# A change to a kernel

A Trainium2 kernel in Tile. Each change is traced through the code before it is run; then its result is given, and at the end why.

## The inputs

From the reference program:

~~~python
D_MODEL = 1024
BATCH = 1
SEQ = 256
DEPTH = 2
CTX_LEN = 256
GRID_W = 64
EPS = 1e-6
NEG = -1e30
LB_FLOOR = 1e-30
ML_HEADS = 4
ML_HD = 96
ML_W = ML_HEADS * ML_HD
ML_CHUNK = 64
M_INIT = -1e30
HG_HEADS = 4
HG_DV = 64
HG_DK = 128
HG_W = HG_HEADS * HG_DV
HG_FW = HG_HEADS * HG_DK
HG_CHUNK = 32
DA_HEADS = 4
DA_HD = 48
DA_VD = 2 * DA_HD
DA_W = DA_HEADS * DA_VD
Q_BLOCK = 128
ROPE_BASE = 10000.0
D_MIX = ML_W + HG_W + DA_W
D_FF = ((8 * D_MODEL + 3 * 256 - 1) // (3 * 256)) * 256
IN_SIZES = (ML_W, ML_W, ML_W, ML_W, 2 * ML_HEADS, 2 * ML_HEADS,
            HG_FW, 2 * HG_FW, HG_W, HG_W,
            2 * DA_HEADS * DA_HD, 2 * DA_HEADS * DA_HD, DA_W)
D_IN = sum(IN_SIZES)
kernel_name = 'hybrid_mlstm_hgrn2_diffattn_dit_block'
_drawn_inputs = setup_inputs
def setup_inputs(seed: int = 0) -> dict:
    key = jax.random.key(seed)
    ks = jax.random.split(key, 24)
    f32 = jnp.float32
    L = DEPTH
    D = D_MODEL
    def nrm(k, shape, s):
        return s * jax.random.normal(k, shape, f32)
    return {
        'x': nrm(ks[0], (BATCH, SEQ, D), 1.0),
        'c': nrm(ks[1], (BATCH, D), 1.0),
        'ctx': nrm(ks[2], (BATCH, CTX_LEN, D), 1.0),
        'c_ctx': nrm(ks[3], (D,), 1.0),
        'w_ada': nrm(ks[4], (L, D, 6 * D), 0.5 * D ** -0.5),
        'b_ada': nrm(ks[5], (L, 6 * D), 0.02),
        'g_pre_mix': 1.0 + nrm(ks[6], (L, D), 0.1),
        'g_post_mix': 1.0 + nrm(ks[7], (L, D), 0.1),
        'g_pre_ffn': 1.0 + nrm(ks[8], (L, D), 0.1),
        'g_post_ffn': 1.0 + nrm(ks[9], (L, D), 0.1),
        'w_in': nrm(ks[10], (L, D, D_IN), D ** -0.5),
        'b_in': nrm(ks[11], (L, D_IN), 0.02),
        'w_out': nrm(ks[12], (L, D_MIX, D), D_MIX ** -0.5),
        'ml_f_bias': jnp.linspace(3.0, 6.0, 2 * ML_HEADS, dtype=f32)[None] + nrm(ks[13], (L, 2 * ML_HEADS), 0.1),
        'ml_norm': 1.0 + nrm(ks[14], (L, ML_W), 0.1),
        'hg_lb': nrm(ks[15], (L, 2 * HG_FW), 1.0),
        'hg_norm': 1.0 + nrm(ks[16], (L, HG_W), 0.1),
        'da_lambda': nrm(ks[17], (L, 4, DA_HD), 0.1),
        'da_norm': 1.0 + nrm(ks[18], (L, DA_VD), 0.1),
        'w_ffn_gate': nrm(ks[19], (L, D, D_FF), D ** -0.5),
        'w_ffn_up': nrm(ks[20], (L, D, D_FF), D ** -0.5),
        'w_ffn_down': nrm(ks[21], (L, D_FF, D), D_FF ** -0.5),
    }
def setup_inputs(seed=0):
    import zlib
    import numpy as np
    out = dict(_drawn_inputs(seed))
    spreads = {}
    factors = {}
    for name, (base, spread) in spreads.items():
        noise = np.random.default_rng([zlib.crc32(name.encode()), seed]).standard_normal(out[name].shape)
        drawn = base * np.exp(spread * noise) if base else spread * noise
        out[name] = jnp.asarray(drawn.astype(out[name].dtype))
    for name, factor in factors.items():
        out[name] = (out[name] * factor).astype(out[name].dtype)
    return out
~~~

## The kernel

This version passes the check below. Parts that the changes do not touch are left out, as marked.

~~~python
import math
from contextlib import ExitStack
import numpy as np
import concourse.bass as bass
import concourse.tile as tile
from concourse import mybir
from concourse.masks import make_identity
from concourse._compat import with_exitstack
F32 = mybir.dt.float32
F32R = mybir.dt.float32r
U8 = mybir.dt.uint8
BF16 = mybir.dt.bfloat16
AF = mybir.ActivationFunctionType
ALU = mybir.AluOpType
AX = mybir.AxisListType
P = 128
D = 1024
KD = D // P
DEPTH = 2
EPS = 1e-6
NEG = -1e30
FLOOR = 1e-30
DFF = 2816
ML_H, ML_D = 4, 96
HG_H, HG_V = 4, 64
DA_H, DA_D, DA_V = 4, 48, 96
GRID_W = 64
O_MLQ, O_MLV, O_MLO, O_MLI = 0, 768, 1152, 1536
O_HGQ, O_HGF, O_HGV = 1552, 2064, 3088
O_DAQ, O_DAV = 3600, 4368
C_U, C_L, C_J, C_COS, C_SIN, C_N = 0, 128, 256, 384, 432, 480
LEVELS = (1, 2, 4, 8, 16, 32, 64)
SMALL = 5
def const_table():
# ... lines 35 to 40 left out
    row = np.repeat(np.arange(n // GRID_W), GRID_W).astype(np.float32)
    col = np.tile(np.arange(GRID_W), n // GRID_W).astype(np.float32)
# ... lines 43 to 49 left out
def mask_table():
    s, t = np.arange(P)[:, None], np.arange(P)[None, :]
    m = [((s % 32) // (2 * lv) == t // (2 * lv)) & ((s % 32) // lv != t // lv) for lv in LEVELS[:SMALL]]
    return np.concatenate([x[:, :32] for x in m], axis=1).astype(np.float32)
def vap(base, off, dims):
    return bass.AP(tensor=base.tensor, offset=base.offset + off,
                   ap=[list(base.ap[0])] + [list(d) for d in dims])
WSP = 2
PK = 7
NPT = 2
NMM = 4
HP1, AHEAD, CHAIN = 20, 2000, 4000
WARM = (7, 0, 10, 0, 2, 4, 6, 3)
NAH = 2
KPOOL = (0, 1, 0, 0, 0, 0, 0)
def lockstep(*gens):
    gens = list(gens)
    while gens:
        for g in list(gens):
            try:
                next(g)
            except StopIteration:
                gens.remove(g)
@with_exitstack
def dit_block(ctx: ExitStack, tc: tile.TileContext, x, c, ctx_in, c_ctx, w_ada, b_ada, g_pre_mix,
# ... lines 75 to 77 left out
    V, S, G, PE, SY = nc.vector, nc.scalar, nc.gpsimd, nc.tensor, nc.sync
    pool = lambda name, bufs=1, **kw: ctx.enter_context(tc.tile_pool(name=name, bufs=bufs, **kw))
# ... lines 80 to 84 left out
    wp = pool("wp")
    sm = pool("sm", 2)
    stg = pool("stg")
    psm = pool("psm", NMM, space=bass.MemoryType.PSUM)
# ... lines 89 to 93 left out
    def nm(s):
        uid[0] += 1
        return f"{s}_{uid[0]}"
    def pst(shape, mm=False):
        if mm:
            return psm.tile(shape, F32, tag="mm", name=nm("mm"))
        return psx.tile(shape, F32, tag="mx", name=nm("mx"))
    r128 = lambda a: a.rearrange("(k p) -> k p", p=P)
    early = ExitStack()
    ep = early.enter_context(tc.tile_pool(name="early", bufs=1, reuse_waits="tile"))
    rowA = ep.tile([40, P], F32, tag="rows", name="rowA")
    aw0 = ep.tile([P, KD, 2, P], F32, tag="aw", name=nm("aw"), bufs=4)
    def load_aw(aw, k, i):
        SY.dma_start(out=aw[:, :, i, :], in_=w_ada[0, :, i * D + k * P:i * D + (k + 1) * P].rearrange("(k p) n -> p k n", p=P))
# ... lines 108 to 112 left out
    R = [None] * 4
    def load_rows():
        for t in range(4):
            R[t] = res.tile([P, D], F32, tag=f"R{t}", name=nm("R"))
            SY.dma_start(out=R[t], in_=(ctx_in if t < 2 else x)[0, (t % 2) * P:(t % 2 + 1) * P, :])
    load_rows()
    ident = const.tile([P, P], F32, tag="ident", name="ident")
    make_identity(nc, ident)
    acc0 = [pst([P, 512], mm=i < NMM) for i in range(4)]
    def warm(n):
        for _ in range(n):
            PE.matmul(acc0[3][:, :P], lhsT=ident, rhs=ident, start=True, stop=True, skip_group_check=True)
    warm(WARM[0])
    with tc.high_priority(offset=AHEAD):
# ... lines 127 to 129 left out
        cc = const.tile([P, 40], F32, tag="cc", name="cc")
        V.tensor_copy(cc, prow[:, 0:40])
        sig = const.tile([P, 16], F32, tag="sig", name="sig")
        S.activation(sig, cc[:, 0:16], AF.Sigmoid)
        csil = const.tile([P, KD, 32], F32, tag="csil", name="csil")
# ... lines 135 to 137 left out
    esel = const.tile([P, 2, 32], F32, tag="esel", name="esel")
# ... lines 139 to 141 left out
    mhalf = const.tile([P, 16], F32, tag="mhalf", name="mhalf")
    V.memset(mhalf, -0.5)
    adaC, ggd = {}, {}
    ADA_COLS = ((0, D), (2 * D,), (3 * D, 4 * D), (5 * D,))
    def ada_group(l, g, place):
# ... lines 147 to 149 left out
        ba = par.tile([P, 512], F32, tag="ba", name=nm("ba"))
# ... lines 151 to 155 left out
        def load(i, k):
            raw = wp.tile([P, D], F32, tag="araw", name=nm("araw"), bufs=2)
            SY.dma_start(out=raw, in_=w_ada[l, k * P:(k + 1) * P, c01[i]:c01[i] + D])
            return raw
        raws = [load(*todo[0])]
        accs = {}
        for n_, (i, k) in enumerate(todo):
            if n_ + 1 < len(todo):
                raws.append(load(*todo[n_ + 1]))
            raw = raws.pop(0)
            if k == 0:
# ... lines 167 to 174 left out
        ps = psa.tile([P, 512], F32, tag="ada", name=nm("ada"))
        for r in kinds:
            for j in range(ns):
                PE.matmul(ps[32 * j:32 * j + 32, :], lhsT=esel[:, r, :], rhs=accs[j // 2][r][:, (j % 2) * 512:(j % 2 + 1) * 512],
                          start=r == 0, stop=r == kinds[-1], skip_group_check=True)
        V.tensor_add(ba[:32 * ns], ps[:32 * ns], ba[:32 * ns])
        if g % 2:
            gp = par.tile([64, 512], F32, tag="gp", name=nm("gp"))
# ... lines 183 to 186 left out
            gd = drp.tile([2, D], F32, tag=f"gd{l}{g}", name=nm("gd"))
# ... lines 188 to 190 left out
        else:
# ... lines 192 to 194 left out
            cm = par.tile([P, 4, 4, 2], F32, tag=f"adaC{g}", name=nm("adaC"))
# ... lines 196 to 200 left out
    def ada_step():
        pace[0] += 1
        if pending and pace[0] % pace[1] == 0:
            try:
                next(pending[0])
            except StopIteration:
                pending.pop(0)
                ada_step_now()
    def ada_step_now():
        if pending:
            try:
                next(pending[0])
            except StopIteration:
                pending.pop(0)
                ada_step_now()
    def ada_flush():
        while pending:
            ada_step_now()
    def wload(srcs, hold=None, eng=None):
        tot = sum(src.shape[1] for src in srcs)
        dims = [P, 4, 256] if tot <= 256 else [P, 2, 512]
        raw = wp.tile(dims, F32, tag="wraw", name=nm("wraw"), bufs=3)
        if hold is not None:
            hi, lo = hold
        else:
            hi = wp.tile(dims, F32R, tag="whi", name=nm("whi"), bufs=2)
            lo = wp.tile(dims, F32R, tag="wlo", name=nm("wlo"), bufs=2)
        n = 0
        for src in srcs:
            nk, w = src.shape[0] // P, src.shape[1]
            SY.dma_start(out=raw[:, :nk, n:n + w], in_=src.rearrange("(k p) n -> p k n", p=P))
            n += w
        with tc.high_priority(offset=AHEAD):
            S.copy(hi[:, :nk, :n], raw[:, :nk, :n])
            (eng or V).tensor_tensor(lo[:, :nk, :n], raw[:, :nk, :n], hi[:, :nk, :n], op=ALU.subtract)
        return hi, lo
    def mm(ps, lhs, rhs, first, last):
        PE.matmul(ps, lhsT=lhs, rhs=rhs, start=first, stop=last, skip_group_check=True)
    def upper(ps, blk, act, t, first):
        hi, _, ks = blk
        for kk, k in enumerate(ks):
            mm(ps, act(0, k, t), hi[:, kk], first and kk == 0, False)
            mm(ps, act(1, k, t), hi[:, kk], False, False)
    def lower(ps, blk, act, t, last):
        _, lo, ks = blk
        for kk, k in enumerate(ks):
            mm(ps, act(0, k, t), lo[:, kk], False, last and k == ks[-1])
    def blocks_of(srcs, holds=None):
        k0 = 0
        for si, pieces in enumerate(srcs):
            nk, n = pieces[0].shape[0] // P, sum(p.shape[-1] for p in pieces)
            hi, lo = wload(pieces, holds and holds[si])
            yield hi[:, :, :n], lo[:, :, :n], range(k0, k0 + nk)
            k0 += nk
    def gemm_tm(srcs, act, tiles, evac, pre=None):
        n = sum(p.shape[-1] for p in srcs[0])
        tiles = list(tiles)
        wide = n > 256
        bank = lambda t: t if wide else t // 2
        banks = {b: pst([P, 512] if wide else [P, 2, 256], mm=True) for b in sorted({bank(t) for t in tiles})}
        dst = lambda t: banks[t][:, :n] if wide else banks[bank(t)][:, t % 2, :n]
        new = lambda t: wide or t - 1 not in tiles or t % 2 == 0
        for si, blk in enumerate(blocks_of(srcs)):
# ... lines 264 to 266 left out
            if wide and end:
                for t in tiles:
                    upper(dst(t), blk, act, t, si == 0)
                    lower(dst(t), blk, act, t, True)
                    evac([t], dst(t))
            else:
# ... lines 273 to 281 left out
    def gemm_bt(cols, act, tiles, evac):
        blks = [list(blocks_of(srcs, holds)) for srcs, holds in cols]
        for t in tiles:
            for ci, bl in enumerate(blks):
                ps = pst([P, 512], mm=True)
                for blk in bl:
                    upper(ps, blk, act, t, blk is bl[0])
                for blk in bl:
                    lower(ps, blk, act, t, blk is bl[-1])
                evac(ci, t, ps)
    def gemm_cm(srcs, t0, t1, evac):
        n = srcs[0][0].shape[-1]
        banks = [pst([P, 512], mm=True) for _ in range(n // P)]
        k0 = 0
        for si, pieces in enumerate(srcs):
            nk = pieces[0].shape[0] // P
            hi, lo = wload(pieces)
            end = si == len(srcs) - 1
            for cb, b in enumerate(banks):
                for kk in range(nk):
                    w = hi[:, kk, cb * P:(cb + 1) * P]
                    mm(b[:, :t1 - t0], w, hT[0][:, k0 + kk, t0:t1], si == 0 and kk == 0, False)
                    mm(b[:, :t1 - t0], w, hT[1][:, k0 + kk, t0:t1], False, False)
            for cb, b in enumerate(banks):
                for kk in range(nk):
                    mm(b[:, :t1 - t0], lo[:, kk, cb * P:(cb + 1) * P], hT[0][:, k0 + kk, t0:t1], False, end and kk == nk - 1)
            k0 += nk
            ada_step()
        for cb, b in enumerate(banks):
            evac(cb, b[:, :t1 - t0])
    def w_src(w, c0, n):
        return [[w[kh * 512:(kh + 1) * 512, c0:c0 + n]] for kh in range(2)]
    def mod_cols(l, which):
        cm = adaC[l, 2 * which]
        gk = "gpm" if which == 0 else "gpf"
        gsrc = cols[:, pos[gk, l]:pos[gk, l] + 8]
        u = par.tile([P, 2, KD], F32, tag=f"u{which}", name=nm("u"))
        for r in range(2):
            V.scalar_tensor_tensor(
                out=u[:, r, :].rearrange("p (j c) -> p j c", j=2),
                in0=cm[:, :, 2:4, r].rearrange("p c j -> p j c"), scalar=1.0,
                in1=gsrc.rearrange("p (j c) -> p j c", j=2),
                op0=ALU.add, op1=ALU.mult)
        return (lambda r, k: u[:, r, k:k + 1]), (lambda r, k: cm[:, k % 4, k // 4, r:r + 1])
    def rstd(ss, n, width):
        o = sm.tile([P, 4], F32, tag="rstd", name=nm("rstd"), bufs=8)
        G.tensor_scalar(o[:, :width], ss, 1.0 / n, EPS, ALU.mult, ALU.add)
        G.tensor_tensor(o[:, :width], o[:, :width], mhalf[:, :width], op=ALU.pow)
        return o[:, :width]
    hT = [hp.tile([P, KD, 512], F32R, tag=f"hT{i}", name=f"hT{i}") for i in range(2)]
    hact = lambda i, k, t: hT[i][:, k, t * P:(t + 1) * P]
    def norm_rows(t, xn):
        ss = sm.tile([P, 1], F32, tag="ss", name=nm("ss"), bufs=4)
        S.activation(xn, R[t], AF.Square, accum_out=ss)
        rs = rstd(ss, D, 1)
        V.tensor_scalar_mul(xn, R[t], rs)
        return xn
    def norm_scr(p_, tag, bufs=1):
        a = p_.tile([P, 4, 768], F32, tag=tag, name=nm("nsc"), bufs=bufs)
        return vap(a, 0, [[D, 2], [1, D]]), vap(a, 2 * D, [[512, 2], [256, 2], [1, 256]])
    def norm_T(u, s, hf, scr, xs=None, ahead=True):
        r = 1 if hf == 0 else 0
        xn, hs = scr
# ... lines 345 to 352 left out
        for kp in range(KD // 2):
# ... lines 354 to 361 left out
            for kk in range(2):
                k = 2 * kp + kk
                src = pt[:, kk].rearrange("p a b -> p (a b)")
                if kk == 0:
                    S.activation(h[:, kk], src, AF.Identity, bias=s(r, k), scale=u(r, k))
                else:
                    V.tensor_scalar(h[:, kk], src, u(r, k), s(r, k), ALU.mult, ALU.add)
            sl = slice(hf * 256, hf * 256 + 256)
            S.copy(hT[0][:, 2 * kp:2 * kp + 2, sl], h)
            V.tensor_sub(hT[1][:, 2 * kp:2 * kp + 2, sl], h, hT[0][:, 2 * kp:2 * kp + 2, sl])
    def post_norm(t, Z, zss, out=None):
        s1 = sm.tile([P, 1], F32, tag="ss", name=nm("ss"), bufs=4)
        V.tensor_scalar(zss, zss, 1.0 / D, EPS, ALU.mult, ALU.add, accum_out=s1)
        rs = sm.tile([P, 1], F32, tag="rstd", name=nm("rstd"), bufs=8)
        G.tensor_tensor(rs, s1, mhalf[:, :1], op=ALU.pow)
        for c_ in (slice(0, D),) if out is None else (slice(0, D // 2), slice(D // 2, D)):
            V.scalar_tensor_tensor(out=R[t][:, c_], in0=Z[:, c_], scalar=rs, in1=R[t][:, c_], op0=ALU.mult, op1=ALU.add)
            if out is not None:
                SY.dma_start(out=out[0, (t - 2) * P:(t - 1) * P, c_], in_=R[t][:, c_])
    def gate_rows(l, which, r, p_):
        t = p_.tile([P, D], F32, tag=f"gg{r}", name=nm("gg"))
        G.dma_start(out=t, in_=ggd[l, which][r].partition_broadcast(P))
        return t
# ... lines 385 to 387 left out
    b1 = const.tile([P, KD], F32, tag="b1", name="b1")
    V.tensor_scalar_add(b1, cc[:, 32:40], 1.0)
    ars, w0s = {}, {}
    def first_mod(k):
        aw = aw0
        if k > 0:
            aw = ep.tile([P, KD, 2, P], F32, tag="aw", name=nm("aw"), bufs=4)
# ... lines 395 to 398 left out
        ps = psa.tile([P, 256], F32, tag="ada", name=nm("ada"))
        for i in range(2):
            for j in range(4):
                PE.matmul(ps[32 * j:32 * j + 32, :], lhsT=csil[:, 2 * j + i, :],
                          rhs=aw[:, 2 * j + i].rearrange("p a b -> p (a b)"), start=i == 0, stop=i == 1, skip_group_check=True)
        ars[k] = ep.tile([P, 2, P], F32, tag="ar", name=nm("ar"), bufs=2)
        with tc.high_priority(offset=AHEAD):
            V.tensor_copy(ars[k], ps.rearrange("p (a b) -> p a b", a=2))
    def first_norm(k):
# ... lines 408 to 412 left out
        us = ep.tile([P, 3, 2], F32, tag="us", name=nm("us"), bufs=4)
        V.reduce_sum(us[:, 0:2], vap(pt, 0, [[P, 2], [1, 2], [32, 4]]), axis=AX.X)
        V.tensor_scalar(us[:, 2], us[:, 1], b1[:, k:k + 1], cc[:, 16 + k:17 + k], ALU.add, ALU.mult)
        V.tensor_scalar_add(us[:, 0], us[:, 0], cc[:, 24 + k:25 + k])
# ... lines 417 to 421 left out
        h = ep.tile([P, 4, P], F32, tag="h0", name=nm("h0"), bufs=2)
        for r in (1, 0):
            src = pts[r].rearrange("p a b -> p (a b)")
            S.activation(hT[0][:, k, 256 - 256 * r:512 - 256 * r], src, AF.Identity, bias=us[:, 0, r:r + 1], scale=us[:, 2, r:r + 1])
            q = 1 - r
            V.tensor_scalar(h[:, 2 * r:2 * r + 2], pts[q], us[:, 2, q:q + 1], us[:, 0, q:q + 1], ALU.mult, ALU.add)
        V.tensor_sub(hT[1][:, k, :], h.rearrange("p a b -> p (a b)"), hT[0][:, k, :])
    def first_product(k):
        hi, lo = (w[:, k % 2, :N0] for w in w0s[k // 2])
        if k == 0:
            warm(WARM[7])
        for t in range(4):
            mm(acc0[t][:, :N0], hact(0, k, t), hi, k == 0, False)
            mm(acc0[t][:, :N0], hact(0, k, t), lo, False, False)
        for t in range(4):
            mm(acc0[t][:, :N0], hact(1, k, t), hi, False, k == KD - 1)
    for k in range(KD + 2):
        if k < KD:
            first_mod(k)
        if k == PK:
            b0_first = vap(stg.tile([P, 4, 768], F32, tag="qk", name=nm("b0")), 0, [[1, 512]])
# ... lines 443 to 446 left out
            rows = ep.tile([P, P], F32, tag="prow", name="rows")
# ... lines 448 to 455 left out
            ct = const.tile([P, C_N], F32, tag="ct", name="ct")
            SY.dma_start(out=ct, in_=ctab)
            lmask = const.tile([P, 32 * SMALL], U8, tag="lmask", name="lmask")
            lmf = ep.tile([P, 32 * SMALL], F32, tag="lmf", name="lmf")
            SY.dma_start(out=lmf, in_=mtab)
        if k == 0:
            xn = ep.tile([P, 4, D], F32, tag="xn", name="xn")
# ... lines 463 to 472 left out
    cols = const.tile([P, P], F32, tag="cols", name="cols")
    V.tensor_copy(cols, prow)
    col = lambda key, i=0: cols[:, pos[key] + i:pos[key] + i + 1]
    ones = const.tile([P, P], F32, tag="ones", name="ones")
    G.memset(ones, 1.0)
    ident2 = const.tile([P, 64], F32R, tag="ident2", name="ident2")
    V.tensor_tensor(ident2, ident[:, 0:64], ident[:, 64:128], op=ALU.add)
    Um, Lm, Jm = (ct[:, o:o + P] for o in (C_U, C_L, C_J))
    lbt = const.tile([P, 8, 8], F32, tag="lbt", name="lbt")
# ... lines 482 to 484 left out
    V.tensor_sub(lbt[:, 2], l1, lbt[:, 0])
    S.activation(lbt[:, 1:3], lbt[:, 1:3], AF.Exp)
    V.tensor_add(lbt[:, 3], lbt[:, 1], lbt[:, 2])
    V.reciprocal(lbt[:, 3], lbt[:, 3])
# ... lines 489 to 494 left out
    for l in range(DEPTH):
# ... lines 496 to 500 left out
        if full:
            turn = [0]
            def place0(kinds):
                turn[0] ^= 2
                return {r: res.tile([P, D], F32, tag=f"R{turn[0] + r}", name=nm("acc")) for r in kinds}
            pending += [ada_group(0, g, place0) for g in (1, 2)]
        mst = ExitStack()
        Y = {t: yp.tile([P, D], F32, tag=f"Y{t}", name=nm("Y")) for t in qt}
        mix = mst.enter_context(tc.tile_pool(name=f"mix{l}", bufs=1, reuse_waits="tile"))
        class Bias:
            def __init__(self, parts, p_=None):
                self.parts, self.row, self.pool = parts, None, p_
            def load(self):
                if self.row is None:
                    if self.pool is None:
                        self.row = mix.tile([P, 256], F32, tag="brow", name=nm("brow"), bufs=2)
                    else:
                        self.row = self.pool.tile([P, 512], F32, tag="brow", name=nm("brow"))
                    o = 0
                    for p in self.parts:
                        SY.dma_start(out=self.row[:, o:o + p.shape[-1]], in_=p.partition_broadcast(P))
                        o += p.shape[-1]
            def __getitem__(self, sl):
                return self.row[sl]
            def over(self, a, b, n):
                return self.row[:, a:b].unsqueeze(1).to_broadcast([P, n, b - a])
        def head_norm(src, tiles, d, y0, gain, act):
            n = len(tiles)
            sq = mix.tile([P, 4, ML_D], F32, tag="hsq", name=nm("hsq"), bufs=1)[:, :n, :d]
            ss = sm.tile([P, 4], F32, tag="hss", name=nm("hss"), bufs=4)
            if act:
                for i in range(n):
                    S.activation(sq[:, i], src[:, i], AF.Square, accum_out=ss[:, i:i + 1])
            else:
                V.tensor_mul(sq, src, src)
                V.reduce_sum(ss[:, :n], sq, axis=AX.X)
            rs = rstd(ss[:, :n], d, n)
            for i, t in enumerate(tiles):
                yv = Y[t][:, y0:y0 + d]
                V.scalar_tensor_tensor(out=yv, in0=src[:, i], scalar=rs[:, i:i + 1], in1=yv if gain is None else gain,
                                       op0=ALU.mult, op1=ALU.mult)
        Vda = mix.tile([P, 4, 384], F32, tag="Vda", name=nm("Vda"))
        Vml = mix.tile([P, 4, ML_H, ML_D + 1], F32, tag="Vml", name=nm("Vml"))
        G.memset(Vml[:, :, :, ML_D:ML_D + 1], 1.0)
        gt = mix.tile([P, 4, 16], F32, tag="gt", name=nm("gt"))
        Fs = mix.tile([P, 4, 2, 4], F32, tag="Fs", name=nm("Fs"))
        gpd = mix.tile([P, 4, 2, 32], F32, tag="gpd", name=nm("gpd"))
        Mr = mix.tile([64, 512], F32, tag="Mr", name=nm("Mr"))
        Mp = mix.tile([P, 512], F32R, tag="Mp", name=nm("Mp"))
        en = mix.tile([P, 4, 2, 4], F32, tag="en", name=nm("en"))
        hst = ExitStack()
        hg = hst.enter_context(tc.tile_pool(name=f"hg{l}", bufs=1, reuse_waits="tile"))
        Vhg = hg.tile([P, 4, 256], F32, tag="Vhg", name=nm("Vhg"))
# ... lines 554 to 556 left out
        def b0_load():
            if l > 0:
                b0.load()
            G.tensor_tensor(b0[:, 136:144], b0[:, 136:144], b0[:, 400:408], op=ALU.add)
        def ev_first(tt, ps):
            for dst, c0, n in ((Vda[:, tt[0], 256:384], 0, 128), (gt[:, tt[0], :], 128, 16), (Vhg[:, tt[0], :], 144, 256)):
                V.tensor_tensor(dst, ps[:, c0:c0 + n], b0[:, c0:c0 + n], op=ALU.add)
# ... lines 564 to 572 left out
        def ml_gates():
            lf = hg.tile([P, 4, 8], F32, tag="lf", name=nm("lf"))
            tmp = hg.tile([P, 4, 8], F32, tag="lft", name=nm("lft"))
            S.activation(tmp, gt[:, :, 8:16], AF.Abs)
            S.activation(tmp, tmp, AF.Exp, scale=-1.0)
            S.activation(tmp, tmp, AF.Ln, bias=1.0)
            V.tensor_scalar_min(lf, gt[:, :, 8:16], 0.0)
            V.tensor_sub(lf, lf, tmp)
            ls = hg.tile([P, 4, 8], F32, tag="ls", name=nm("ls"))
# ... lines 582 to 588 left out
            fp = pst([P, 4, 8])
            PE.matmul(fp, lhsT=ones, rhs=ls, start=True, stop=False, skip_group_check=True)
            for c0, tri in ((0, Um), (4, Lm)):
                PE.matmul(fp[:, :, c0:c0 + 4], lhsT=tri, rhs=lf[:, :, c0:c0 + 4], start=False, stop=True, skip_group_check=True)
            V.tensor_copy(Fs, fp[:, :, :].rearrange("p t (d h) -> p t d h", d=2))
            G.memset(gpd, 0.0)
            V.tensor_sub(gpd[:, :, :, 0:4], gt[:, :, 0:8].rearrange("p t (d h) -> p t d h", d=2), Fs)
            pr = pst([64, 4, P])
            for t in range(4):
                PE.matmul(pr[0:32, t, :], lhsT=gpd[:, t, 0, :], rhs=ident, start=True, stop=True)
            for n_, t in enumerate(order):
                PE.matmul(pr[32:64, n_, :], lhsT=gpd[:, t, 1, :], rhs=Jm, start=True, stop=True)
            cma = hg.tile([64, 512], F32, tag="cma", name=nm("cma"))
            cmb = hg.tile([64, 512], F32, tag="cmb", name=nm("cmb"))
# ... lines 603 to 612 left out
            V.tensor_tensor(en, vap(pmt, 0, [[64, 4], [32, 2], [1, 4]]), Fs, op=ALU.add)
            S.activation(en, en, AF.Exp, scale=-1.0)
        Ohg = hg.tile([P, 4, 256], F32, tag="Ohg", name=nm("Ohg"))
        Fh, Kh, Qh = {}, {}, {}
        nbf = const.tile([P, 8], F32, tag=f"nbf{l}", name=f"nbf{l}")
        G.tensor_scalar(nbf, cols[:, pos["bqf", l] + 4:pos["bqf", l] + 12], -1.0, 0.0, ALU.mult, ALU.add)
        def hg_proj(hpair):
            for dd in range(2):
                def ev_f(cb, ps, dd=dd):
                    h = 2 * hpair + cb
                    if dd == 0:
                        Fh[h] = hg.tile([P, 2, 512], F32, tag="Fh", name=nm("Fh"), bufs=2)
                        Kh[h] = hg.tile([P, 2, 512], F32, tag="Kh", name=nm("Kh"), bufs=2)
                    ch = dd * 4 + h
                    S.activation(Fh[h][:, dd], ps, AF.Sigmoid, bias=col(("bqf", l), 4 + ch))
                    S.activation(Kh[h][:, dd], ps, AF.Sigmoid, bias=nbf[:, ch:ch + 1], scale=-1.0)
                    if full:
                        G.tensor_scalar(Fh[h][:, dd], Fh[h][:, dd], 1.0, FLOOR, ALU.mult, ALU.add)
# ... lines 631 to 635 left out
            def ev_q(cb, ps):
                h = 2 * hpair + cb
                Qh[h] = hg.tile([P, 512], F32, tag="Qraw", name=nm("Qraw"), bufs=2)
                S.activation(Qh[h][:, q0:], ps, AF.Sigmoid, bias=col(("bqf", l), h))
                V.scalar_tensor_tensor(out=Qh[h][:, q0:], in0=ps, scalar=col(("bqf", l), h), in1=Qh[h][:, q0:],
                                       op0=ALU.add, op1=ALU.mult)
            gemm_cm(w_src(w_in[l], O_HGQ + hpair * 256, 256), q0, 512, ev_q)
        nt = len(qt)
        def hg_mix(h):
            F_, K_, q_ = Fh[h], Kh[h], Qh[h]
            Q = hg.tile([P, 2, 512], F32, tag="Qd", name=nm("Qd"), bufs=2)
            ks = hg.tile([P, 512], F32, tag="Ck", name=nm("ksum"), bufs=2)
            att = hg.tile([P, 4, P], F32, tag="att", name=nm("att"), bufs=2)
            V.tensor_tensor(ks[:, q0:], K_[:, 0, q0:], K_[:, 1, q0:], op=ALU.add)
            atd = hg.tile([P, 4, 32], F32, tag="atd", name=nm("atd"), bufs=2)
            pa = pst([P, 4, 32])
            for t in qt:
                for g in range(4):
                    c = slice(t * P + 32 * g, t * P + 32 * g + 32)
                    PE.matmul(pa[32 * g:32 * g + 32, t, :], lhsT=ks[:, c], rhs=q_[:, c], start=True, stop=True, skip_group_check=True)
            S.copy(atd[:, qt[0]:], pa[:, qt[0]:])
            for e in range(2):
                V.tensor_mul(Q[:, e, q0:], q_[:, q0:], F_[:, 1 - e, q0:])
            yield
            T = F_
            for li, m in enumerate(LEVELS):
                n = 512 // m
                C = hg.tile([P, 512], F32, tag="Ck", name=nm("Ck"), bufs=2)
                npair = 256 // m
                pq0 = q0 // (2 * m)
                np_ = npair - pq0
                S.copy(C[:, q0:].rearrange("p (a b i) -> p b a i", b=2, i=m),
                       vap(K_, 2 * m * pq0, [[512 + m, 2], [2 * m, np_], [1, m]]))
                w = 32 if li <= SMALL else 64
                ng, x = P // w, li >= SMALL
                pl = pst([P, 4, w])
                for t in qt:
                    for g in range(ng):
                        c = t * P + w * g
                        if x:
                            PE.matmul(pl[w * g:w * g + w, t, :], lhsT=C[:, c:c + w], rhs=Q[:, 1 - g % 2, c + w - 2 * w * (g % 2):][:, :w],
                                      start=True, stop=True, skip_group_check=True)
                        else:
                            PE.matmul(pl[w * g:w * g + w, t, :].rearrange("p (a b i) -> p a b i", b=2, i=m), lhsT=C[:, c:c + w],
                                      rhs=vap(Q, c, [[2 * m, w // (2 * m)], [512 + m, 2], [1, m]]), start=True, stop=True, skip_group_check=True)
                if x:
                    for g in range(ng):
                        c = w * (g ^ 1)
                        S.copy(att[w * g:w * g + w, qt[0]:, c:c + w], pl[w * g:w * g + w, qt[0]:])
                else:
                    V.copy_predicated(atd[:, qt[0]:], lmask[:, 32 * li:32 * li + 32].unsqueeze(1).to_broadcast([P, nt, 32]), pl[:, qt[0]:])
                if li == SMALL - 1:
                    for g in range(4):
                        c = slice(32 * g, 32 * g + 32)
                        S.copy(att[c, qt[0]:, c], atd[c, qt[0]:])
                (G if KPOOL[li] else V).tensor_tensor(vap(K_, 0, [[512 + m, 2], [2 * m, npair], [1, m]]),
                                vap(K_, 0, [[512 + m, 2], [2 * m, npair], [1, m]]),
# ... lines 693 to 696 left out
                T2 = hg.tile([P, 2, n // 2], F32, tag=f"T{li % 2}{h % 2}", name=nm("T"))
                V.tensor_tensor(T2, vap(T, 0, [[n, 2], [2, n // 2]]), vap(T, 1, [[n, 2], [2, n // 2]]), op=ALU.mult)
                T = T2
                yield
            odd = h % 2
            att2 = hg.tile([P, 512], F32, tag="Ck" if odd else "att2", name=nm("att2"), bufs=1 + odd).rearrange("p (a b) -> p a b", a=4)
            p2 = pst([P, 4, P])
            for t in qt:
                if t % 2 == 1:
                    lhs, rhs = K_[:, 0, (t - 1) * P:t * P], Q[:, 1, t * P:(t + 1) * P]
                else:
                    lhs, rhs = K_[:, 1, (t + 1) * P:(t + 2) * P], Q[:, 0, t * P:(t + 1) * P]
                PE.matmul(p2[:, t, :], lhsT=lhs, rhs=rhs, start=True, stop=True)
            S.copy(att2[:, qt[0]:], p2[:, qt[0]:])
            V.tensor_scalar_mul(Q[:, 1, 384:512], Q[:, 1, 384:512], T[:, 0, 2:3])
            V.tensor_scalar_mul(Q[:, 0, 256:384], Q[:, 0, 256:384], T[:, 1, 3:4])
# ... lines 713 to 715 left out
            att3 = hg.tile([P, 512], F32, tag="Ck" if odd else "att3", name=nm("att3"), bufs=1 + odd).rearrange("p (a b) -> p a b", a=2)
            p3 = pst([P, 2, 256])
            for s_ in range(2):
                PE.matmul(p3[:, s_, :], lhsT=K_[:, 0, s_ * P:(s_ + 1) * P], rhs=Q[:, 1, 256:512], start=True, stop=False)
                PE.matmul(p3[:, s_, :], lhsT=K_[:, 1, s_ * P:(s_ + 1) * P], rhs=Q[:, 0, 256:512], start=False, stop=True)
            S.copy(att3, p3)
            fin[h] = [(att[:, t, :], t, t) for t in qt] + [(att2[:, t, :], t ^ 1, t) for t in qt] + [(att3[:, s_, :], s_, 2) for s_ in range(2)]
        fin = {}
        def hg_out(h0):
            po = pst([P, 512])
            nb = len(fin[h0])
            for n_ in range(nb):
                for i in range(2):
                    a, s_, t = fin[h0 + i][n_]
                    PE.matmul(po[64 * i:64 * i + 64, t * P:t * P + a.shape[1]], lhsT=Vhg[:, s_, (h0 + i) * HG_V:(h0 + i + 1) * HG_V], rhs=a,
                              start=n_ == 0, stop=n_ == nb - 1, skip_group_check=True)
            oT = hg.tile([P, 2, 512], F32, tag="Qd", name=nm("oT"), bufs=2)[:, 0, :]
            S.copy(oT[:, q0:], po[:, q0:])
            pt = pst([P, 4, P])
            for t in qt:
                PE.transpose(pt[:, t, :], oT[:, t * P:(t + 1) * P], ident)
            S.copy(Ohg[:, qt[0]:, h0 * HG_V:(h0 + 2) * HG_V], pt[:, qt[0]:])
        hg_proj(0)
        ml_gates()
# ... lines 740 to 742 left out
        def ev_g(tt, ps):
            for i, t in enumerate(tt):
                g_ = Y[t][:, 384:640]
                V.tensor_add(g_, ps[:, i], bg[:, :])
                sg = hg.tile([P, 256], F32, tag="sgt", name=nm("sgt"), bufs=1)
                S.activation(sg, g_, AF.Sigmoid)
                V.tensor_mul(g_, g_, sg)
# ... lines 750 to 756 left out
        def add_bias(dst, w, nb, bb):
            return lambda tt, ps: V.tensor_tensor(dst[:, tt[0]:tt[-1] + 1, w:w + nb], ps[:, :, :nb],
                                                  bb.over(0, nb, len(tt)), op=ALU.add)
        qk = stg.tile([P, 4, 768], F32, tag="qk", name=nm("qk"))
# ... lines 761 to 766 left out
        mlw = wst.enter_context(tc.tile_pool(name=f"mlw{l}", bufs=1, reuse_waits="tile"))
        dst_ = ExitStack()
        da = dst_.enter_context(tc.tile_pool(name=f"da{l}", bufs=1, reuse_waits="tile"))
        lv = da.tile([P, 4, DA_D], F32, tag="lv", name=nm("lv"))
        G.dma_start(out=lv, in_=da_lambda[l].rearrange("a d -> (a d)").partition_broadcast(P))
        dgain = da.tile([P, DA_V], F32, tag="dgain", name=nm("dgain"))
        G.dma_start(out=dgain, in_=da_norm[l].partition_broadcast(P))
        G.tensor_scalar(dgain, dgain, 1.0 - lam_init, 0.0, ALU.mult, ALU.add)
        lp = da.tile([P, 2, DA_D], F32, tag="lp", name=nm("lp"))
        V.tensor_mul(lp, lv[:, 0::2, :], lv[:, 1::2, :])
        lm = da.tile([P, 4], F32, tag="lm", name=nm("lm"))
        V.reduce_sum(lm[:, 0:2], lp, axis=AX.X)
        S.activation(lm[:, 0:2], lm[:, 0:2], AF.Exp)
        V.tensor_sub(lm[:, 2:3], lm[:, 1:2], lm[:, 0:1])
        V.tensor_scalar_add(lm[:, 3:4], lm[:, 2:3], -lam_init)
        qkT = [da.tile([P, 4, 512], F32, tag=f"qkT{i}", name=nm("qkT")) for i in range(2)]
        for t in range(4):
            pad = da.tile([P, 16, 64], F32, tag="e", name=nm("pad"), bufs=2)
            G.memset(pad[:, :, DA_D:64], 0.0)
            u0_ = 0 if t in qt else 8
            if t < 2:
                G.tensor_scalar(pad[:, u0_:, 0:DA_D], qk[:, t, u0_ * DA_D:768].rearrange("p (u d) -> p u d", d=DA_D),
                                1.0, 0.0, ALU.mult, ALU.add)
            else:
                src = qk[:, t, :].rearrange("p (u a b e) -> p u a b e", u=16, a=2, b=2)
                dv = pad[:, :, 0:DA_D].rearrange("p u (a b e) -> p u a b e", a=2, b=2)
                tab = lambda o: ct[:, o + 24 * (t - 2):o + 24 * (t - 2) + 24].rearrange(
                    "p (a e) -> p a e", a=2).unsqueeze(1).to_broadcast([P, 16, 2, 12])
                cs, sn = tab(C_COS), tab(C_SIN)
                ra = da.tile([P, 16, 2, 12], F32, tag="ra", name=nm("ra"), bufs=1)
                x1, x2 = src[:, :, :, 0, :], src[:, :, :, 1, :]
                V.tensor_tensor(dv[:, :, :, 0, :], x1, cs, op=ALU.mult)
                V.tensor_tensor(ra, x2, sn, op=ALU.mult)
                V.tensor_tensor(dv[:, :, :, 0, :], dv[:, :, :, 0, :], ra, op=ALU.subtract)
                ra = da.tile([P, 16, 2, 12], F32, tag="ra", name=nm("ra"), bufs=1)
                V.tensor_tensor(dv[:, :, :, 1, :], x1, sn, op=ALU.mult)
                V.tensor_tensor(ra, x2, cs, op=ALU.mult)
                V.tensor_tensor(dv[:, :, :, 1, :], dv[:, :, :, 1, :], ra, op=ALU.add)
            for i in range(2):
                if i == 0 and t not in qt:
                    continue
                pt = pst([P, 4, P])
                for pr_ in range(4):
                    PE.transpose(pt[:, pr_, :], pad[:, i * 8 + 2 * pr_:i * 8 + 2 * pr_ + 2, :].rearrange("p u d -> p (u d)"), ident)
                S.copy(qkT[i][:, :, t * P:(t + 1) * P], pt)
        sc = DA_D ** -0.5
        def da_tile(t):
            nk = 512 if t >= 2 else 256
            n_ = nk // P
            for h in range(DA_H):
                mx = sm.tile([P, 8], F32, tag="damx", name=nm("damx"), bufs=4)
                pp = []
                for j in range(2):
                    ps = pst([P, 512])
                    PE.matmul(ps[:, :nk], lhsT=qkT[0][64 * j:64 * j + DA_D, h, t * P:(t + 1) * P],
                              rhs=qkT[1][64 * j:64 * j + DA_D, h, :nk], start=True, stop=True)
                    V.reduce_max(mx[:, j:j + 1], ps[:, :nk], axis=AX.X)
                    pp.append(ps)
                V.tensor_scalar_mul(mx[:, 2:4], mx[:, 0:2], -sc)
                e = da.tile([P, 2, 512], F32, tag="e", name=nm("e"), bufs=2)
                for j in range(2):
                    S.activation(e[:, j, :nk], pp[j][:, :nk], AF.Exp, bias=mx[:, 2 + j:3 + j], scale=sc, accum_out=mx[:, 4 + j:5 + j])
                yield
                V.reciprocal(mx[:, 6:8], mx[:, 4:6])
                V.tensor_mul(mx[:, 7:8], mx[:, 7:8], lm[:, 3:4])
                a = e[:, 0]
                V.tensor_scalar_mul(a[:, :nk], a[:, :nk], mx[:, 6:7])
                V.scalar_tensor_tensor(out=a[:, :nk], in0=e[:, 1, :nk], scalar=mx[:, 7:8], in1=a[:, :nk], op0=ALU.mult, op1=ALU.add)
                pt = pst([P, 4, P])
                for kt in range(n_):
                    PE.transpose(pt[:, kt, :], a[:, kt * P:(kt + 1) * P], ident)
                aT = da.tile([P, 4, P], F32, tag="aT", name=nm("aT"), bufs=2)
                S.copy(aT[:, :n_], pt[:, :n_])
                yield
                po = pst([P, DA_V])
                for kt in range(n_):
                    PE.matmul(po, lhsT=aT[:, kt, :], rhs=Vda[:, kt, h * DA_V:(h + 1) * DA_V],
                              start=kt == 0, stop=kt == n_ - 1)
                Oda = da.tile([P, 1, DA_V], F32, tag="Oda", name=nm("Oda"), bufs=2)
                S.copy(Oda[:, 0], po)
                head_norm(Oda, (t,), DA_V, 640 + h * DA_V, dgain, True)
                yield
        fwd = lambda s_, lo, hi: [(max(s_ * P, lo), hi)]
        rev = lambda s_, lo, hi: [(max(a, lo), min(b, hi)) for a, b in
                                  {0: [(0, 128), (256, 512)], 1: [(0, 512)], 2: [(256, 384)], 3: [(256, 512)]}[s_]]
        Ws = {}
        def ml_W(h, hf):
            lo, hi = hf * 256, hf * 256 + 256
            W = Ws[h, hf] = {}
            for d_ in range(2):
                c_ = 32 * d_ + h
                pm = pst([P, 256])
                PE.matmul(pm, lhsT=ident2[:, c_:c_ + 1].to_broadcast([P, P]), rhs=Mp[:, lo:hi], start=True, stop=True)
                for s_ in range(2 * hf + 2):
                    rng = [(a, b) for a, b in (rev if d_ else fwd)(s_, lo, hi) if b > a]
                    if not rng:
                        continue
                    a0 = min(a for a, _ in rng)
                    Dt = mlw.tile([P, max(b for _, b in rng) - a0], F32, tag=f"W{d_}{s_ if hf else ((0, 3), (2, 0))[d_][s_]}",
                                  name=nm("Dt"), bufs=ML_H)
                    W[d_, s_] = Dt, rng, a0
                    for a, b in rng:
                        S.activation(Dt[:, a - a0:b - a0], pm[:, a - lo:b - lo], AF.Exp, bias=gpd[:, s_, d_, h:h + 1], scale=-1.0)
                    a = s_ * P - a0
                    if s_ >= 2 * hf:
                        sgn = -1 if d_ else 1
                        G.affine_select(out=Dt[:, a:a + P], in_=Dt[:, a:a + P], pattern=[[sgn, P]], base=0,
                                        channel_multiplier=-sgn, compare_op=ALU.is_ge, fill=0.0)
                yield
        def chain(*gens):
            for g in gens:
                yield from g
        def spaced(gen, n):
            for _ in gen:
                for _ in range(n):
                    yield
        w_all = spaced(chain(*[ml_W(h, 1) for h in range(ML_H)]), WSP)
        if full:
            lockstep(chain(da_tile(2), da_tile(0)), chain(da_tile(3), da_tile(1)), w_all)
        else:
            lockstep(da_tile(2), da_tile(3), w_all)
        for i in range(3):
            bb = Bias([b_in[l, O_MLV + i * 256:O_MLV + (i + 1) * 256]])
            def ev_vo(tt, ps, i=i, bb=bb):
                c_ = 0
# ... lines 892 to 907 left out
        mqk = stg.tile([P, 4, 768], F32, tag="qk", name=nm("mqk"))
# ... lines 909 to 913 left out
        ggp = gst.enter_context(tc.tile_pool(name=f"gg{l}", bufs=1, side="right", reuse_waits="tile"))
        dst_ = ExitStack()
        ml = dst_.enter_context(tc.tile_pool(name=f"ml{l}", bufs=1, reuse_waits="tile"))
        mTs = {}
        def ml_T(h):
            mT = ml.tile([ML_D, 2, 512], F32, tag="mT", name=nm("mT"), bufs=4)
            mTs[h] = mT
            for i in range(2):
# ... lines 922 to 927 left out
                if i == 0:
                    S.copy(mT[:, 0, t0 * P:], src)
                else:
                    S.mul(mT[:, 1, :], src, ML_D ** -0.5)
        def ml_half(h, hf):
            mT = mTs[h]
            lo, hi = hf * 256, hf * 256 + 256
            W = Ws.pop((h, hf))
            for s_ in range(2 * hf + 2):
                pq = pst([P, 256], mm=hf == halves[0])
                PE.matmul(pq, lhsT=mT[:, 1, s_ * P:(s_ + 1) * P], rhs=mT[:, 0, lo:hi], start=True, stop=True)
                for d_ in range(2):
                    if (d_, s_) in W:
# ... lines 941 to 943 left out
            yield
            po = pst([P, 2, 2, ML_D + 1])
            for i, t in enumerate((2 * hf, 2 * hf + 1)):
                for d_ in range(2):
                    ss_ = [s_ for s_ in range(4) if (d_, s_) in W and any(a <= t * P < b for a, b in W[d_, s_][1])]
                    for n_, s_ in enumerate(ss_):
                        PE.matmul(po[:, i, d_, :], lhsT=W[d_, s_][0][:, t * P - W[d_, s_][2]:(t + 1) * P - W[d_, s_][2]], rhs=Vml[:, s_, h, :],
                                  start=n_ == 0, stop=n_ == len(ss_) - 1)
            rd = sm.tile([P, 2, 2], F32, tag="rd", name=nm("rd"), bufs=4)
            V.scalar_tensor_tensor(out=rd, in0=po[:, :, :, ML_D], scalar=-1.0, in1=en[:, 2 * hf:2 * hf + 2, :, h],
                                   op0=ALU.mult, op1=ALU.max)
            V.tensor_tensor(rd, rd, po[:, :, :, ML_D], op=ALU.max)
            V.reciprocal(rd, rd)
            Oml = ml.tile([P, 2, ML_D], F32, tag="Oml", name=nm("Oml"), bufs=4)
            for i in range(2):
                ov = Oml[:, i]
                S.activation(ov, po[:, i, 0, :ML_D], AF.Copy, scale=rd[:, i, 0:1])
                V.scalar_tensor_tensor(out=ov, in0=po[:, i, 1, :ML_D], scalar=rd[:, i, 1:2], in1=ov, op0=ALU.mult, op1=ALU.add)
            head_norm(Oml, (2 * hf, 2 * hf + 1), ML_D, h * ML_D, None, True)
            yield
        gcol = par.tile([P, KD], F32, tag="gcol", name=nm("gcol"))
# ... lines 965 to 967 left out
        def y_T(hf, kps):
            for kp in kps:
# ... lines 970 to 973 left out
                for kk in range(2):
                    k = 2 * kp + kk
                    src = pt[:, kk].rearrange("p a b -> p (a b)")
                    dh = hT[0][:, k, hf * 256:hf * 256 + 256]
                    S.activation(dh, src, AF.Copy, scale=gcol[:, k:k + 1])
                    V.scalar_tensor_tensor(out=hT[1][:, k, hf * 256:hf * 256 + 256], in0=src, scalar=gcol[:, k:k + 1],
                                           in1=dh, op0=ALU.mult, op1=ALU.subtract)
        Z, zss = {}, {}
        zbank = {}
        def out_mm(t, cb, w, k0, upper, first, last):
            ps = zbank[t, cb // 2][:, cb % 2]
            for kk in range(4):
                mm(ps, hact(0, k0 + kk, t), w[:, kk], first and cb % 2 == kk == 0, last and kk == 3)
                if upper:
                    mm(ps, hact(1, k0 + kk, t), w[:, kk], False, False)
        def ev_z(t, j):
            ps = zbank[t, j].rearrange("p a b -> p (a b)")
            cs_ = slice(j * 512, (j + 1) * 512)
            V.tensor_mul(Z[t][:, cs_], ps, gg1[0 if t >= 2 else 1][:, cs_])
            sq = sm.tile([P, 512], BF16, tag="sqz", name=nm("sqz"), bufs=1)
            S.activation(sq, ps, AF.Square, accum_out=zss[t][:, j:j + 1])
        def out_first(hf):
            tt_ = (2 * hf, 2 * hf + 1)
            for t in tt_:
                for j in range(2):
                    zbank[t, j] = pst([P, 2, 256], mm=True)
            for cb in range(4):
                hi, lo = wload([w_out[l, 512:1024, cb * 256:(cb + 1) * 256]])
                for t in tt_:
                    out_mm(t, cb, hi, 4, True, True, False)
                for t in tt_:
                    out_mm(t, cb, lo, 4, False, False, False)
        def out_rest(hf):
            tt_ = (2 * hf, 2 * hf + 1)
            for t in tt_:
                Z[t] = yp.tile([P, D], F32, tag=f"Y{t}", name=nm("Z"))
                zss[t] = sm.tile([P, 2], F32, tag=f"zss{t}", name=nm("zss"))
            ws = {}
            for cb in range(4):
                hi, lo = ws[cb] = wload([w_out[l, 0:512, cb * 256:(cb + 1) * 256]])
                if full or cb < 2:
                    for t in tt_:
                        out_mm(t, cb, hi, 0, True, False, False)
                    for t in tt_:
                        out_mm(t, cb, lo, 0, False, False, True)
                        if cb % 2:
                            ev_z(t, cb // 2)
# ... lines 1021 to 1052 left out
        if l + 1 < DEPTH:
            accq = stg.tile([P, 4, 768], F32, tag="qk", name=nm("accq"))
            turn1 = [0]
            def place1(kinds):
                turn1[0] ^= 1
                if turn1[0]:
                    return {r: vap(accq, D * r, [[1, D]]) for r in kinds}
                return {r: ff.tile([P, D], F32, tag="acc", name=nm("acc")) if r else vap(accq, 2 * D, [[1, D]]) for r in kinds}
            pending += [ada_group(l, 3, place1)] + [ada_group(l + 1, g, place1) for g in range(4)]
        with tc.tile_pool(name=f"ff{l}", bufs=1, reuse_waits="tile") as ff:
# ... lines 1063 to 1074 left out
            Z = {t: yp.tile([P, D], F32, tag=f"Y{t}", name=nm("Z")) for t in qt}
            zss = {t: sm.tile([P, 2], F32, tag=f"zss{t}", name=nm("zss")) for t in qt}
            groups = [(0, 8), (8, 8), (16, 6)]
            for gi, (c0, ncb) in enumerate(groups):
                GT = {}
                if gi == len(groups) - 1:
                    gg = {r: gate_rows(l, 1, r, ggp) for r in ((0, 1) if full else (0,))}
                alloc = lambda: [ff.tile([P, 2, 512], F32R, tag=f"GT{i}", name=nm("GT"), bufs=4) for i in range(2)]
# ... lines 1083 to 1085 left out
                for cp, a, b in blocks:
# ... lines 1087 to 1091 left out
                    def ev_gate(cb, ps):
                        sg = ff.tile([P, 512], F32, tag="sg", name=nm("sg"), bufs=3)
                        S.activation(sg[:, :n], ps, AF.Silu)
                        sgs[cb] = sg
                    def ev_up(cb, ps, cp=cp):
                        sg = sgs[cb]
                        V.tensor_mul(sg[:, :n], sg[:, :n], ps)
                        S.copy(GT[cp][0][:, cb, a:b], sg[:, :n])
                        V.tensor_sub(GT[cp][1][:, cb, a:b], sg[:, :n], GT[cp][0][:, cb, a:b])
                    gemm_cm(w_src(w_gate[l], cc_, 256), a, b, ev_gate)
# ... lines 1102 to 1107 left out
                def d_src(cb):
                    return [[w_down[l, (c0 + k) * P:(c0 + k + 2) * P, cb * 512:(cb + 1) * 512]] for k in range(0, ncb, 2)]
                def ev_d(t, ps, cb):
                    cs_ = slice(cb * 512, (cb + 1) * 512)
                    zs = Z[t][:, cs_]
                    if gi == 0:
                        V.tensor_copy(zs, ps)
                    else:
                        V.tensor_add(zs, zs, ps)
                    if last:
                        sq = sm.tile([P, 512], BF16, tag="sqz", name=nm("sqz"), bufs=1)
                        S.activation(sq, zs, AF.Square, accum_out=zss[t][:, cb:cb + 1])
                        (V if cb else G).tensor_tensor(zs, zs, gg[1 if t < 2 else 0][:, cs_], op=ALU.mult)
                for tt_ in ([(0, 1), (2, 3)] if last and full else [qt]):
                    for cb in range(2):
                        if last and cb:
                            hold = [ff.tile([P, 2, 512], F32R, tag=f"GT{i}", name=nm("wh"), bufs=4) for i in range(2)]
# ... lines 1125 to 1136 left out
                                def late_norm(u=u0, s=s0, scr=scr, xs=xs):
                                    with tc.high_priority(offset=CHAIN):
                                        norm_T(u, s, 1, scr, xs)
        gst.close()
_INS = ['x', 'c', 'ctx', 'c_ctx', 'w_ada', 'b_ada', 'g_pre_mix', 'g_post_mix', 'g_pre_ffn', 'g_post_ffn',
        'w_in', 'b_in', 'w_out', 'ml_f_bias', 'ml_norm', 'hg_lb', 'hg_norm', 'da_lambda', 'da_norm',
        'w_ffn_gate', 'w_ffn_up', 'w_ffn_down']
def kernel(**inputs):
# ... lines 1145 to 1150 left out
    for name, a in named:
        arrays[f"in_{name}_dram"] = a
        args.append(nc.dram_tensor(f"in_{name}_dram", a.shape, mybir.dt.from_np(a.dtype), kind="ExternalInput").ap())
    args.append(nc.dram_tensor("out_0_dram", (1, 256, D), F32, kind="ExternalOutput").ap())
# ... lines 1155 to 1159 left out
~~~

## The check

Each version is built for the chip and then run in the instruction-level simulator with its race detector on. The run must end, and the outputs must be finite and agree with the reference within bounds. A version can fail by a data race, a semaphore race, a deadlock, NaN or inf, wrong values, a read of memory that it has not written, or a refusal by the build. The simulator fills memory that was never written with NaN and refuses most reads of bytes that still belong to an earlier tile. Tile gives a tile its slot at its first write; tiles of one tag take their slots in the order in which the code first writes them, while other ready work may be reordered; a deadlock over slots is found when the kernel is built.

## Change 1, to the kernel above

~~~diff
--- before.py
+++ after.py
@@ -814,23 +814,21 @@
             nk = 512 if t >= 2 else 256
             n_ = nk // P
             for h in range(DA_H):
-                mx = sm.tile([P, 8], F32, tag="damx", name=nm("damx"), bufs=4)
-                pp = []
+                mx = sm.tile([P, 8], F32, tag="damx", name=nm("damx"), bufs=6)
+                pp = [pst([P, 512]) for _ in range(2)]
+                pv = [p_[:, :nk] for p_ in pp]
                 for j in range(2):
-                    ps = pst([P, 512])
-                    PE.matmul(ps[:, :nk], lhsT=qkT[0][64 * j:64 * j + DA_D, h, t * P:(t + 1) * P],
+                    PE.matmul(pv[j], lhsT=qkT[0][64 * j:64 * j + DA_D, h, t * P:(t + 1) * P],
                               rhs=qkT[1][64 * j:64 * j + DA_D, h, :nk], start=True, stop=True)
-                    V.reduce_max(mx[:, j:j + 1], ps[:, :nk], axis=AX.X)
-                    pp.append(ps)
+                    V.reduce_max(mx[:, j:j + 1], pv[j], axis=AX.X)
                 V.tensor_scalar_mul(mx[:, 2:4], mx[:, 0:2], -sc)
                 e = da.tile([P, 2, 512], F32, tag="e", name=nm("e"), bufs=2)
                 for j in range(2):
-                    S.activation(e[:, j, :nk], pp[j][:, :nk], AF.Exp, bias=mx[:, 2 + j:3 + j], scale=sc, accum_out=mx[:, 4 + j:5 + j])
+                    S.activation(e[:, j, :nk], pv[j], AF.Exp, bias=mx[:, 2 + j:3 + j], scale=sc, accum_out=mx[:, 4 + j:5 + j])
                 yield
                 V.reciprocal(mx[:, 6:8], mx[:, 4:6])
-                V.tensor_mul(mx[:, 7:8], mx[:, 7:8], lm[:, 3:4])
+                V.scalar_tensor_tensor(out=mx[:, 7:8], in0=mx[:, 7:8], scalar=mx[:, 4:5], in1=lm[:, 3:4], op0=ALU.mult, op1=ALU.mult)
                 a = e[:, 0]
-                V.tensor_scalar_mul(a[:, :nk], a[:, :nk], mx[:, 6:7])
                 V.scalar_tensor_tensor(out=a[:, :nk], in0=e[:, 1, :nk], scalar=mx[:, 7:8], in1=a[:, :nk], op0=ALU.mult, op1=ALU.add)
                 pt = pst([P, 4, P])
                 for kt in range(n_):
@@ -843,7 +841,7 @@
                     PE.matmul(po, lhsT=aT[:, kt, :], rhs=Vda[:, kt, h * DA_V:(h + 1) * DA_V],
                               start=kt == 0, stop=kt == n_ - 1)
                 Oda = da.tile([P, 1, DA_V], F32, tag="Oda", name=nm("Oda"), bufs=2)
-                S.copy(Oda[:, 0], po)
+                S.activation(Oda[:, 0], po, AF.Copy, scale=mx[:, 6:7])
                 head_norm(Oda, (t,), DA_V, 640 + h * DA_V, dgain, True)
                 yield
         fwd = lambda s_, lo, hi: [(max(s_ * P, lo), hi)]
~~~

### Trace

1. The diff, hunk by hunk, all inside `da_tile`.
- Hunk 1a: tag `damx` in pool `sm` goes from `bufs=4` to `bufs=6`; shape [128, 8] fp32 unchanged.
- Hunk 1b: both PSUM score tiles (tag `mx`, pool `psx`, [128, 512] fp32) are created before the `j` loop; `pv[j]` is the view `[:, :nk]`, used by the matmul, `reduce_max` and the Exp.
- Hunk 1c: `tensor_mul` on `mx[:, 7:8]` becomes a `scalar_tensor_tensor` with pointer scalar `mx[:, 4:5]` and `in1=lm[:, 3:4]`.
- Hunk 1d: `V.tensor_scalar_mul(a[:, :nk], a[:, :nk], mx[:, 6:7])` is removed.
- Hunk 2: `S.copy(Oda[:, 0], po)` becomes an activation Copy with `scale=mx[:, 6:7]`.

2. Arithmetic. Write s0 = `mx[:, 4]`, s1 = `mx[:, 5]`, the row sums from `accum_out`, and L = `lm[:, 3]`. `V.reciprocal(mx[:, 6:8], mx[:, 4:6])` gives column 6 = 1/s0, column 7 = 1/s1.
- Before: column 7 = L/s1; a = e0/s0 + e1·L/s1; Oda = a·V.
- After: `(in0 op0 scalar) op1 in1` gives column 7 = (1/s1 · s0) · L. Both operations are multiplications, so operand order is immaterial. Then a' = e1·L·s0/s1 + e0 = s0·a.
- Is `in1=a` now the raw e0? `a = e[:, 0]`, written by the Exp for j = 0, and nothing scales it any more: yes.
- Is column 4 still s0 at that read? The reciprocal writes columns 6:8 only, so column 4 holds the sum.

3. Does the deferred scale fall on the right axis? `mx` has the query token of tile `t` on its partitions, since `lhsT=qkT[0][..., t * P:(t + 1) * P]` puts queries on the output partitions. `PE.transpose(pt[:, kt, :], a[:, kt * P:(kt + 1) * P], ident)` gives [key, query]. `PE.matmul(po, lhsT=aT[:, kt, :], rhs=Vda[:, kt, ...])` computes aT.T @ V, shape [128 queries, 96]. Row p of `po` is s0[p]·(a·V)[p], and `scale=mx[:, 6:7]` multiplies it by 1/s0[p]. `head_norm` then sees the old value, so EPS weighs the same in `rstd`.

4. Range. Each e is exp(sc·(x − max)), in (0, 1], with one entry at about 1 per row. So s0 and s1 lie in about [1, nk], nk = 512 for t = 2, 3 and 256 for t = 0, 1. The ratio s0/s1 lies in [1/512, 512]. All tiles on the path (`e`, `pt`, `aT`, `po`, `Oda`) are F32. No overflow or zero divisor arises; the difference is a few fp32 roundings.

5. PSUM tiles. Does creating two tiles at once hold two banks earlier? A slot is given at the first write. The first writes are still matmul j = 0 into `pp[0]`, then matmul j = 1 into `pp[1]`. Their last readers are still the two Exp activations. Per head the order of first writes under tag `mx` stays `pp[0]`, `pp[1]`, `pt`, `po`. The line that sizes `psx` is left out; the demand on it is the same at every point of the program order. Each tile is 2048 B per partition, one bank, and the two row-tile matmuls (partitions 0 and 64) write separate tiles. The Trainium skill, PSUM — Partial Sum Buffer, warns that different row tiles may not write one bank at once; two live tiles mean two banks. `pv[j]` at nk = 256 covers columns 0..255 for writer and readers alike, so nothing unwritten is read.

6. Lifetime of `mx`. Its last read moves from stage 2 (after the first `yield`) to stage 3. Could the slots run out? `lockstep` advances generator A (`da_tile(2)`, then `da_tile(0)`), generator B (`da_tile(3)`, then `da_tile(1)`) and `w_all` by one step each per round.
- Round 1: A writes tile 0, B writes tile 1.
- Round 2: both run stage 2. Round 3: both read column 6, the last use.
- Round 4: tiles 2 and 3; last use in round 6. Round 7: tiles 4 and 5.
- Round 10: tile 6 needs a released slot; tiles 0 and 1 ended in round 3.
- Round 13: `chain` moves to t = 0 and t = 1, tiles 8 and 9, with tiles 0 to 7 finished in program order.
- Round 22: tiles 14 and 15, last use in round 24. Without `full`, the count ends at tile 7.
At most two tiles are live in program order against six slots. Every release that a new write waits for precedes that write in the code, which leaves no cycle.

7. Who writes column 6 before the new read? `V.reciprocal(mx[:, 6:8], ...)` in stage 2 of the same head, on the same tile. The name `mx` is local to each generator, so at stage 3 it still names this head's tile. The new VectorE instruction rewrites column 7 only. The read is on ScalarE; Tile derives the wait from the access to the tile.

8. Legality. The new `scalar_tensor_tensor` has `in0`, the scalar and `in1` in SBUF, fp32, [128, 1], all starting at partition 0. The Trainium skill, VectorE: DVE Perf Modes, says the compiler refuses differing start partitions among these inputs, and that inputs in different quadrants can hang; here all three start in quadrant 0. Output equals `in0` exactly, one element per partition. The activation reads `po` from PSUM with a [128, 1] SBUF pointer as scale and writes SBUF; the Trainium skill, ScalarE: Activation LUTs, allows pointer scales and lists copy in every table set, so no load is added. The form `AF.Copy, scale=rd[:, i, 0:1]` in `ml_half` shows the builder takes it.

9. Neighbours and removed waits. The new VectorE instruction reads column 7 directly after the reciprocal writes it, and the next one uses column 7 as pointer scalar. These same-engine read-after-write pairs need semaphores, which Tile draws from the declared operands. The removed multiply had a dependency on the Exp that wrote `e[:, 0]`. The following instruction names `in1=a[:, :nk]` and `in0=e[:, 1, :nk]` itself, so that dependency is tracked there. `po` keeps one reader, on ScalarE, after the last matmul.

10. Space. Two more `damx` slots of 32 B per partition add 64 B, or a little more with padding. Several pool lines are left out, so the SBUF total cannot be formed.

11. Weighing. The algebra closes, the scale lies on the query partitions, the order of PSUM writes is unchanged and the slot count covers the longer lifetime. The riskiest new access is the late read `scale=mx[:, 6:7]`, closed by the reciprocal in the same head and by `bufs=6` against two live tiles. The remaining possibility is a refusal for 64 B of SBUF, which no printed line supports. The forecast is a pass.

Verdict before the run: it passes the check (chance of passing: 91 in 100).

### Result

The version passed the check. It also gave the right result on a Trainium2 chip.

## Why change 1 passed

A near version failed with a data race:

~~~text
PsumBankConflict: PSUM bank conflict (core 0): PE WRITE(mx_540_3219) and the earlier PE WRITE(mx_540_3219) both use PSUM bank 5, partitions 0-31, and nothing orders them: the earlier instruction is PE instruction #1941 and engine PE is only synchronized with PE instructions through #1912. PSUM collision: two Tensor Engine matmuls from different row tiles (stationary operands at SBUF partitions 0 and 64, tiling mode 64x128) write the same PSUM bank quadrant (partitions 0-127 and 0-127) without ordering. The PE array runs different row tiles of one tiling mode concurrently; on trn2 this is NRT error 1004 (PSUM_COLLISION) at 4 or more fp32 columns per matmul and silently wrong sums at 1-2 colum [cut]
~~~

From that version to this one:

~~~diff
--- before.py
+++ after.py
@@ -816,13 +816,10 @@
             for h in range(DA_H):
                 mx = sm.tile([P, 8], F32, tag="damx", name=nm("damx"), bufs=6)
-                pp = [pst([P, 512]) for _ in range(2)] if nk > 256 else [pst([P, 2, 256])]
-                pv = [pp[j][:, :] if nk > 256 else pp[0][:, j] for j in range(2)]
+                pp = [pst([P, 512]) for _ in range(2)]
+                pv = [p_[:, :nk] for p_ in pp]
                 for j in range(2):
                     PE.matmul(pv[j], lhsT=qkT[0][64 * j:64 * j + DA_D, h, t * P:(t + 1) * P],
-                              rhs=qkT[1][64 * j:64 * j + DA_D, h, :nk], start=True, stop=True, skip_group_check=True)
-                    if nk > 256:
-                        V.reduce_max(mx[:, j:j + 1], pv[j], axis=AX.X)
-                if nk <= 256:
-                    V.reduce_max(mx[:, 0:2], pp[0], axis=AX.X)
+                              rhs=qkT[1][64 * j:64 * j + DA_D, h, :nk], start=True, stop=True)
+                    V.reduce_max(mx[:, j:j + 1], pv[j], axis=AX.X)
                 V.tensor_scalar_mul(mx[:, 2:4], mx[:, 0:2], -sc)
                 e = da.tile([P, 2, 512], F32, tag="e", name=nm("e"), bufs=2)
~~~

The place most likely to break is the pair of score matmuls in `da_tile`. `lhsT=qkT[0][64 * j:64 * j + DA_D, ...]` starts at SBUF partition 0 for j = 0 and 64 for j = 1: two row tiles, both writing PSUM partitions 0-127. `pp = [pst([P, 512]) for _ in range(2)]` gives each its own tile of 512 × 4 = 2048 B per partition, one full bank, even at nk = 256, where `pv` uses half of it.

The near version had `[pst([P, 2, 256])]` for nk = 256: one tile of 2 × 256 × 4 = 2048 B, written at `pp[0][:, j]` by both matmuls. The message names two PE writes of `mx_540_3219` in bank 5, stationary operands at partitions 0 and 64, nothing ordering them; these match the j = 0 and j = 1 matmuls, the only PE writes whose outputs the diff regroups. The rule comes from the message and from the page cited in step 5: different row tiles may not write one bank at the same time, and software must order them. Disjoint columns do not help. The near version on a chip: not run.

The arithmetic also holds: column 7 of `mx` gains the factor `mx[:, 4:5]`, `po` has queries on its partitions, and `scale=mx[:, 6:7]` divides the sum out before `head_norm`.

The trace in hindsight. Step 5 decided it: two tiles, two banks, one per row tile, which is the line the near version lost. Steps 2 and 3 closed the algebra.

Step 5 rested on the left-out line that sizes `psx`; step 10 could not form the SBUF total. Step 8 closed pointer-scale Copy partly on the same form in `ml_half`. The pass settles all three: the build found the slots, the 64 B and a legal operand. The chip run gave the right result too. The trace did not test packing both scores into one bank at nk = 256, since this version does not do it.

To carry over. When a change regroups the PSUM outputs of matmuls whose `lhsT` operands start at different SBUF partitions, check that each row tile still writes its own tile and bank, for every branch of a size such as `nk`.
